# A change to a kernel

A Trainium2 kernel in Tile. Each change is traced through the code before it is run; then its result is given, and at the end why.

## The inputs

From the reference program:

~~~python
D_MODEL = 2048
BATCH = 1
SEQ = 256
DEPTH = 1
CTX_LEN = 256
GRID_W = 64
Q_BLOCK = 128
ROPE_THETA = 10000.0
EPS = 1e-6
ADA_CHUNKS = 6
A_HEADS = 16
A_KV_HEADS = 4
A_HEAD_DIM = 128
B_HEADS = 8
B_HEAD_DIM = 64
B_V_DIM = 2 * B_HEAD_DIM
A_Q = A_HEADS * A_HEAD_DIM
A_KV = A_KV_HEADS * A_HEAD_DIM
B_QK = B_HEADS * 2 * B_HEAD_DIM
B_V = B_HEADS * B_V_DIM
KV_WIDTH = 2 * A_KV + B_QK + B_V
IN_WIDTH = KV_WIDTH + A_Q + B_QK + 2 * D_MODEL
D_FF = -(-8 * D_MODEL // (3 * 256)) * 256
kernel_name = "hybrid_gqa_diffattn_prefix_dit_block"
_drawn_inputs = setup_inputs
def setup_inputs(seed: int = 0) -> dict:
    key = jax.random.key(seed)
    ks = jax.random.split(key, 24)
    f32 = jnp.float32
    L = DEPTH
    def w(k, shape, fan_in, s=1.0):
        return jax.random.normal(k, shape, f32) * (s * fan_in ** -0.5)
    def gain(k, shape):
        return 1.0 + 0.05 * jax.random.normal(k, shape, f32)
    return {
        'x': jax.random.normal(ks[0], (BATCH, SEQ, D_MODEL), f32),
        'c': jax.random.normal(ks[1], (BATCH, D_MODEL), f32),
        'ctx': jax.random.normal(ks[2], (BATCH, CTX_LEN, D_MODEL), f32),
        'c_ctx': jax.random.normal(ks[3], (D_MODEL,), f32),
        'w_ada': w(ks[4], (L, D_MODEL, ADA_CHUNKS * D_MODEL), D_MODEL, 0.5),
        'b_ada': 0.02 * jax.random.normal(ks[5], (L, ADA_CHUNKS * D_MODEL), f32),
        'norm1_g': gain(ks[6], (L, D_MODEL)),
        'w_in': w(ks[7], (L, D_MODEL, IN_WIDTH), D_MODEL),
        'q_norm_a': gain(ks[8], (L, A_HEAD_DIM)),
        'k_norm_a': gain(ks[9], (L, A_HEAD_DIM)),
        'q_norm_b': gain(ks[10], (L, B_HEAD_DIM)),
        'k_norm_b': gain(ks[11], (L, B_HEAD_DIM)),
        'lam_q1': 0.1 * jax.random.normal(ks[12], (L, B_HEAD_DIM), f32),
        'lam_k1': 0.1 * jax.random.normal(ks[13], (L, B_HEAD_DIM), f32),
        'lam_q2': 0.1 * jax.random.normal(ks[14], (L, B_HEAD_DIM), f32),
        'lam_k2': 0.1 * jax.random.normal(ks[15], (L, B_HEAD_DIM), f32),
        'subln_g': gain(ks[16], (L, B_V_DIM)),
        'w_br_a': w(ks[17], (L, A_Q, D_MODEL), A_Q),
        'w_br_b': w(ks[18], (L, B_V, D_MODEL), B_V),
        'w_out': w(ks[19], (L, D_MODEL, D_MODEL), D_MODEL),
        'norm2_g': gain(ks[20], (L, D_MODEL)),
        'w_ff_gate': w(ks[21], (L, D_MODEL, D_FF), D_MODEL),
        'w_ff_up': w(ks[22], (L, D_MODEL, D_FF), D_MODEL),
        'w_ff_down': w(ks[23], (L, D_FF, D_MODEL), D_FF),
    }
def setup_inputs(seed=0):
    import zlib
    import numpy as np
    out = dict(_drawn_inputs(seed))
    spreads = {}
    factors = {'norm1_g': 8.0,
     'q_norm_a': 8.0,
     'k_norm_a': 8.0,
     'q_norm_b': 8.0,
     'k_norm_b': 8.0,
     'lam_q1': 8.0,
     'lam_k1': 4.166,
     'lam_q2': 64.0,
     'lam_k2': 8.0,
     'subln_g': 7.505,
     'norm2_g': 3.681}
    for name, (base, spread) in spreads.items():
        noise = np.random.default_rng([zlib.crc32(name.encode()), seed]).standard_normal(out[name].shape)
        drawn = base * np.exp(spread * noise) if base else spread * noise
        out[name] = __import__('jax').numpy.asarray(drawn.astype(out[name].dtype))
    for name, factor in factors.items():
        out[name] = (out[name] * factor).astype(out[name].dtype)
    return out
~~~

## The kernel

This version passes the check below. Parts that the changes do not touch are left out, as marked.

~~~python
import math
from contextlib import ExitStack, nullcontext
import numpy as np
import concourse.bass as bass
import concourse.tile as tile
from concourse import mybir
from concourse._compat import with_exitstack
from concourse.masks import make_identity
F32 = mybir.dt.float32
F32R = mybir.dt.float32r
AF = mybir.ActivationFunctionType
ALU = mybir.AluOpType
AX = mybir.AxisListType
P = 128
D = 2048
NKT = D // P
SEQ = 256
CTX = 256
GRID_W = 64
ROPE_THETA = 10000.0
EPS = 1e-6
AH, AKV, AD = 16, 4, 128
BH, BD, BV = 8, 64, 128
KVW = 3072
# ... lines 25 to 28 left out
DFF = 5632
LAM_INIT = 0.8 - 0.6 * math.exp(-0.3 * 0)
CG = 512
WK = 2
WRAW = 7
BIG = 15
WHI = 3
WLO = 3
TURN = 3
TURN2 = 5
STEPS = ((0, 1), (1, 1), (2, 2), (4, 4), (8, 4), (12, 4))
@with_exitstack
def hybrid_block(ctx: ExitStack, tc: tile.TileContext, t: dict, out: bass.AP):
    nc = tc.nc
    big = ctx.enter_context(tc.tile_pool(name="big", bufs=BIG))
    wp = ctx.enter_context(tc.tile_pool(name="wp", bufs=3))
    tab = ctx.enter_context(tc.tile_pool(name="tab", bufs=1))
    scr = ctx.enter_context(tc.tile_pool(name="scr", bufs=2))
    sm = ctx.enter_context(tc.tile_pool(name="sm", bufs=4))
    dram = ctx.enter_context(tc.tile_pool(name="dram", bufs=1, space=bass.MemoryType.DRAM))
    psum = ctx.enter_context(tc.tile_pool(name="psum", bufs=2, space=bass.MemoryType.PSUM))
    def big_tile(name, dt=F32):
        return big.tile([P, 2048], dt, tag="big", name=name)
    def mm_ps(name="mm"):
        return psum.tile([P, CG], F32, tag="mm", bufs=4, name=name)
    def tp_ps(name="tp"):
        return psum.tile([P, CG], F32, tag="tp", bufs=2, name=name)
    def s_ps(name="s"):
        return psum.tile([P, CG], F32, tag="s", bufs=2, name=name)
    def scratch(name, n=CG, dt=F32, tag="scr", bufs=3):
        return scr.tile([P, n], dt, tag=tag, bufs=bufs, name=name)
    def small(name, n):
        return sm.tile([P, n], F32, tag=f"sm{n}", name=name)
    ident = tab.tile([P, P], F32, name="ident")
    make_identity(nc, ident)
    neghalf = tab.tile([P, 8], F32, name="neghalf")
    nc.gpsimd.memset(neghalf, -0.5)
    ones = tab.tile([P, 32], F32, name="ones")
    nc.gpsimd.memset(ones, 1.0)
    cst = scratch("cst", CG, tag="sq", bufs=2).rearrange("p (k m) -> p k m", m=32)
    nc.gpsimd.memset(cst, 0.0)
    head = scratch("head", P)[0:80, :]
    nc.sync.dma_start(out=head, in_=t["head"])
    warm = small("warm", 1)
    nc.scalar.activation(out=warm, in_=neghalf[:, 0:1], func=AF.Silu)
    sums = tab.tile([P, 24], F32, name="sums")
    ssq, r_tok = sums[:, 0:16].rearrange("p (i q) -> p i q", i=4), sums[:, 20:24]
    nc.gpsimd.memset(sums, EPS)
    tok_in = {}
    def load_tokens(src, i):
        tok_in[i] = big_tile(f"tok{i}")
        for h in range(2):
            nc.sync.dma_start(out=tok_in[i][:, h * 2 * CG:(h + 1) * 2 * CG],
                              in_=src[0, i % 2 * P:(i % 2 + 1) * P, h * 2 * CG:(h + 1) * 2 * CG])
    load_tokens(t["x"], 2)
    nc.scalar.activation(out=head[0:32, :], in_=head[0:32, :], func=AF.Silu)
    hps = tp_ps("hps")
    nc.tensor.transpose(out=hps[:, 0:80], in_=head, identity=ident[0:80, 0:80])
    nc.vector.tensor_copy(out=cst[:, :, 0:2], in_=hps[:, 0:32].rearrange("p (w k) -> p k w", w=2))
    vt = tab.tile([P, 80], F32, name="vt")
    nc.vector.tensor_copy(out=vt, in_=hps[:, 0:80])
    sc = vt[:, 0:32].rearrange("p (w k) -> p w k", w=2)
    bada = vt[:, 32:64]
    g1 = vt[:, 64:80]
    last_pow = []
    def rstd_of(ss, n, dim, name, by=1.0):
        r = small(name, n)
        nc.vector.tensor_scalar(out=r, in0=ss, scalar1=by / dim, scalar2=EPS * by, op0=ALU.mult, op1=ALU.add)
        last_pow.append(nc.gpsimd.tensor_tensor(out=r, in0=r, in1=neghalf[:, 0:n], op=ALU.pow))
        return r
    def squares_act(i, c0=CG, c1=3 * CG, late=None):
        mid = tok_in[i][:, c0:c1]
        with tc.issue_after(late.ins) if late else nullcontext():
            nc.scalar.activation(out=mid, in_=mid, func=AF.Square, scale=D ** -0.5, accum_out=ssq[:, i, 0:1])
    def squares_dve(i, parts=(0, 3), late=None):
        with tc.issue_after(late.ins) if late else nullcontext():
            for n, q in enumerate(parts):
                src = tok_in[i][:, q * CG:(q + 1) * CG]
                dst = src if q else scratch("junk", tag="p", bufs=4)
                held = nc.vector.scalar_tensor_tensor(out=dst, in0=src, scalar=1.0 / D, in1=src, op0=ALU.mult, op1=ALU.mult,
                                                      accum_out=ssq[:, i, 1 + n:2 + n])
        return held
    def row_norm(i):
        r = r_tok[:, i:i + 1]
        nc.vector.tensor_reduce(out=r, in_=ssq[:, i, :], axis=AX.X, op=ALU.add)
        last_pow.append(nc.gpsimd.tensor_tensor(out=r, in0=r, in1=neghalf[:, 0:1], op=ALU.pow))
        xt = tok_in[i][:, 0:P]
        nc.vector.tensor_scalar(out=xt, in0=xt, scalar1=r, scalar2=None, op0=ALU.mult)
    r_of = []
    def spread_rstd():
        r_all = big_tile("r_all")[:, 0:4 * P].rearrange("p (i c) -> p i c", i=4)
        r_of.append(r_all)
        diag = scratch("diag")
        nc.vector.tensor_tensor(out=diag.rearrange("p (i c) -> p i c", i=4), in0=ident.unsqueeze(1).to_broadcast([P, 4, P]),
                                in1=r_tok.unsqueeze(2).to_broadcast([P, 4, P]), op=ALU.mult)
        ps = tp_ps("r_all")
        for g in range(4):
            nc.tensor.matmul(ps[32 * g:32 * g + 32, :], lhsT=ones, rhs=diag, start=True, stop=True)
        nc.scalar.copy(out=r_all, in_=ps.rearrange("p (i c) -> p i c", i=4))
    tok_t = {}
    def load_turned(q):
        tok_t[q] = big_tile(f"tok_t{q}").rearrange("p (i k c) -> p i k c", i=4, c=P)
        k0 = 1 if q == 0 else 0
        for i, nm in ((2, "x_t"), (0, "ctx_t")):
            nc.sync.dma_start(out=tok_t[q][:, i:i + 2, k0:], in_=t[nm][q].rearrange("p i (k c) -> p i k c", c=P)[:, :, k0:])
    def small_loads():
        kept = tab.tile([P, BV + AD + BD], F32, name="kept")
        nc.sync.dma_start(out=kept, in_=t["kept"].partition_broadcast(P).rearrange("p l d -> p (l d)"))
        used = scratch("used", 4 * BD + AD + BD, tag="p", bufs=4)
        nc.sync.dma_start(out=used, in_=t["used"].partition_broadcast(P).rearrange("p l d -> p (l d)"))
        turns_in = scratch("cs", 2 * AD + 2 * BD, tag="p", bufs=4)
        nc.sync.dma_start(out=turns_in, in_=t["rope"])
        lamv = used[:, 0:4 * BD].rearrange("p (i c) -> p i c", i=4)
        gains = {"ka": kept[:, BV:BV + AD], "kb": kept[:, BV + AD:], "qa": used[:, 4 * BD:4 * BD + AD], "qb": used[:, 4 * BD + AD:]}
        cosin = {"a": turns_in[:, 0:2 * AD].rearrange("p (i w c) -> p i w c", i=2, w=2),
                 "b": turns_in[:, 2 * AD:].rearrange("p (i w c) -> p i w c", i=2, w=2)}
        return lamv, kept[:, 0:BV], gains, cosin
    rope = {}
    neglam = sums[:, 8:9]
    def tables():
        for br, hd in (("a", AD), ("b", BD)):
            half = hd // 2
            for qk in ("q", "k"):
                g, tb = gains[qk + br], tab.tile([P, 2, 2, hd], F32, name=f"rp_{qk}{br}")
                for i in range(2):
                    for w in range(2):
                        for h in range(2):
                            nc.gpsimd.tensor_tensor(out=tb[:, i, w, h * half:(h + 1) * half], in0=cosin[br][:, i, w, :],
                                                    in1=g[:, h * half:(h + 1) * half], op=ALU.mult)
                rope[qk + br] = tb
    def lambdas():
        nc.vector.tensor_scalar(out=gsub, in0=gsub, scalar1=1.0 - LAM_INIT, scalar2=None, op0=ALU.mult)
        nc.vector.tensor_tensor(out=lamv[:, 0:2, :], in0=lamv[:, 0:2, :], in1=lamv[:, 2:4, :], op=ALU.mult)
        lam = small("lam", 2)
        nc.vector.tensor_reduce(out=lam, in_=lamv[:, 0:2, :], axis=AX.X, op=ALU.add)
        nc.scalar.activation(out=lam, in_=lam, func=AF.Exp)
        nc.vector.tensor_tensor(out=neglam, in0=lam[:, 1:2], in1=lam[:, 0:1], op=ALU.subtract)
        nc.vector.tensor_scalar(out=neglam, in0=neglam, scalar1=-LAM_INIT, scalar2=None, op0=ALU.add)
    last_hi, last_lo = [], []
    def load_raw(r0, c0, n=2):
        raw = wp.tile([P, WK, CG], F32, tag="wraw", bufs=WRAW, name="wraw")
        nc.sync.dma_start(out=raw[:, 0:n], in_=w_in[r0:r0 + P, c0:c0 + n * CG].rearrange("p (k c) -> p k c", c=CG))
        return raw
    def load_pair(r0, c0):
        return split_w(load_raw(r0, c0), WK)
    def load_w(src, r0, c0, nk=WK, in_big=False):
        raw = wp.tile([P, WK, CG], F32, tag="wraw", bufs=WRAW, name="wraw")
        nc.sync.dma_start(out=raw[:, 0:nk], in_=src[r0:r0 + nk * P, c0:c0 + CG].rearrange("(k p) c -> p k c", p=P))
        return split_w(raw, nk, in_big)
    def split_w(raw, nk, in_big=False, late=None):
        if in_big:
            both = big_tile("wbig", F32R).rearrange("p (h k c) -> p h k c", h=2, c=CG)
            hi, lo = both[:, 0], both[:, 1]
        else:
            hi = wp.tile([P, WK, CG], F32R, tag="whi", bufs=WHI, name="whi")
            lo = wp.tile([P, WK, CG], F32R, tag="wlo", bufs=WLO, name="wlo")
        with tc.issue_after(late[0].ins) if late else nullcontext():
            last_hi.append(nc.scalar.copy(out=hi[:, 0:nk], in_=raw[:, 0:nk]))
        with tc.issue_after(late[1].ins) if late else nullcontext():
            last_lo.append(nc.vector.tensor_tensor(out=lo[:, 0:nk], in0=raw[:, 0:nk], in1=hi[:, 0:nk].bitcast(F32), op=ALU.subtract))
        return hi, lo
    def mm3(ps, ah, al, wh, wl, first, last, skip=False):
        nc.tensor.matmul(ps, lhsT=ah, rhs=wh, start=first, stop=False, skip_group_check=skip)
        nc.tensor.matmul(ps, lhsT=ah, rhs=wl, start=False, stop=False, skip_group_check=skip)
        return nc.tensor.matmul(ps, lhsT=al, rhs=wh, start=False, stop=last, skip_group_check=skip)
    def split(hi, lo, src):
        nc.scalar.copy(out=hi, in_=src)
        return nc.vector.tensor_tensor(out=lo, in0=src, in1=hi.bitcast(F32), op=ALU.subtract)
    class Parts:
        def __init__(self, name, nkt):
            self.name, self.nkt, self.tiles = name, nkt, {}
        def tile4(self, g):
            if g not in self.tiles:
                self.tiles[g] = big_tile(f"{self.name}{g}", F32R).rearrange("p (h k c) -> p h k c", h=2, c=SEQ)
            return self.tiles[g]
        def at(self, kt, c0=0, n=SEQ):
            v = self.tile4(kt // 4)
            return v[:, 0, kt % 4, c0:c0 + n], v[:, 1, kt % 4, c0:c0 + n]
        def four(self, g, c0=0, n=SEQ):
            v = self.tile4(g)
            return v[:, 0, :, c0:c0 + n], v[:, 1, :, c0:c0 + n]
    w_in = t["w_in"][0]
    w_ada = t["w_ada"][0]
    xT = Parts("xT", NKT)
    acc = {}
    for nm, n in (("ka", 1), ("va", 1), ("kb", 2), ("vb", 2)):
        acc[nm] = [big_tile(f"{nm}{i}") for i in range(n)]
    kv_of = [("ka", 0), ("va", 0), ("kb", 0), ("kb", 1), ("vb", 0), ("vb", 1)]
    def ada_cond(k0, nk):
        ncol = nk * P
        kk = 2 * CG // ncol
        n0 = k0 * P * 2 * D // (P * 2 * CG)
        mod = []
        for part in range(2):
            aps = s_ps("ada")
            held = []
            for q in range(0, NKT, kk):
                wt = wp.tile([P, 2 * CG], F32, tag="wraw", bufs=WRAW, name="wada").rearrange("p (k c) -> p k c", c=ncol)
                nc.sync.dma_start(out=wt, in_=t["ada_t"][n0].rearrange("p (k c) -> p k c", c=ncol))
                n0 += 1
                held += [(q + j, wt[:, j, :]) for j in range(kk)]
                last = q + kk == NKT
                if len(held) < 4 * kk and not last:
                    continue
                for k, rhs in held:
                    g = k % 4
                    last_pe[0] = nc.tensor.matmul(aps[32 * g:32 * g + 32, 0:ncol], lhsT=cst[:, k, :], rhs=rhs, start=(k < 4), stop=(k >= NKT - 4))
                held = []
                if last:
                    asb = scratch("asb")
                    last_asb.append(nc.scalar.copy(out=asb[:, 0:ncol], in_=aps[:, 0:ncol]))
                yield None
                if last:
                    atp = tp_ps("atp")
                    for j in range(nk):
                        nc.tensor.transpose(out=atp[:, j * P:(j + 1) * P], in_=asb[:, j * P:(j + 1) * P], identity=ident)
                    m = small(f"mod{part}", 8)
                    mv = m[:, 0:2 * nk].rearrange("p (j w) -> p j w", w=2)
                    nc.vector.tensor_reduce(
                        out=mv, in_=atp[:, 0:ncol].rearrange("p (j g m) -> p j m g", g=4, m=32)[:, :, 0:2, :],
                        axis=AX.X, op=ALU.add)
                    nc.vector.tensor_tensor(out=mv, in0=mv,
                                            in1=bada[:, part * NKT + k0: part * NKT + k0 + nk].unsqueeze(2).to_broadcast([P, nk, 2]), op=ALU.add)
                    mod.append(mv)
        shift, scale = mod
        nc.vector.scalar_tensor_tensor(out=scale, in0=scale, scalar=1.0,
                                       in1=g1[:, k0:k0 + nk].unsqueeze(2).to_broadcast([P, nk, 2]), op0=ALU.add, op1=ALU.mult)
        cond_of[k0] = (shift, scale)
    last_pe, last_asb = [None], []
    cond_of = {}
    cT_of = {}
    def modulated(k0, nk):
        shift, scale = cond_of[k0]
        cT = big_tile("cT", F32R).rearrange("p (h k c) -> p h k c", h=2, c=CTX)
        cT_of[k0] = cT
        for w in range(2):
            for j in range(0, nk, 2):
                hx = scratch("hx")
                m = min(2, nk - j)
                kt, i0 = k0 + j, 2 - 2 * w
                v, k = (xT.tile4(kt // 4), kt % 4) if w == 0 else (cT, j)
                for jj in range(m):
                    z = hx[:, jj * SEQ:(jj + 1) * SEQ]
                    s_c, b_c = scale[:, j + jj, w:w + 1], shift[:, j + jj, w:w + 1]
                    nc.vector.scalar_tensor_tensor(out=z.rearrange("p (i c) -> p i c", i=2), in0=tok_t[kt // 4][:, i0:i0 + 2, kt % 4 + jj, :],
                                                   scalar=s_c, in1=r_of[0][:, i0:i0 + 2, :], op0=ALU.mult, op1=ALU.mult)
                    hi, lo = [v[:, x, k + jj, :] for x in range(2)]
                    nc.scalar.activation(out=hi, in_=z, func=AF.Identity, bias=b_c)
                    nc.vector.scalar_tensor_tensor(out=lo, in0=z, scalar=b_c, in1=hi.bitcast(F32), op0=ALU.add, op1=ALU.subtract)
                yield None
    firsts, last_first, first_hi = {}, [], []
    def keep_busy(n):
        idle = mm_ps("idle")
        with tc.issue_after(last_pe[0].ins):
            for _ in range(n):
                nc.tensor.transpose(out=idle[:, 0:P], in_=ident, identity=ident)
    turned_first = {}
    def turn_first(tok):
        turned_first[tok] = tp_ps("xtp")[:, 0:P]
        last_pe[0] = nc.tensor.transpose(out=turned_first[tok], identity=ident, in_=tok_in[tok][:, 0:P])
    def mod_first(tok):
        k0, nk = steps[0]
        shift, scale = cond_of[k0]
        w, c0 = (0, (tok - 2) * P) if tok >= 2 else (1, tok * P)
        if k0 not in cT_of:
            cT_of[k0] = big_tile("cT", F32R).rearrange("p (h k c) -> p h k c", h=2, c=CTX)
        tp = turned_first[tok]
        hx = scratch("hx")[:, 0:P]
        v = xT.tile4(0) if w == 0 else cT_of[k0]
        hi, lo = [v[:, x, 0, c0:c0 + P] for x in range(2)]
        first_hi.append(nc.scalar.activation(out=hi, in_=tp, func=AF.Identity, scale=scale[:, 0, w:w + 1], bias=shift[:, 0, w:w + 1]))
        nc.vector.tensor_scalar(out=hx, in0=tp, scalar1=scale[:, 0, w:w + 1], scalar2=shift[:, 0, w:w + 1], op0=ALU.mult, op1=ALU.add)
        last_first.append(nc.vector.tensor_tensor(out=lo, in0=hx, in1=hi.bitcast(F32), op=ALU.subtract))
        firsts[tok] = hi, lo
    def kv_first(tok, cgs):
        hi, lo = firsts[tok]
        ps = {cg: mm_ps() for cg in cgs}
        for cg in cgs:
            wh, wl = ws0[cg]
            nc.tensor.matmul(ps[cg], lhsT=hi, rhs=wh, start=True, stop=False)
            nc.tensor.matmul(ps[cg], lhsT=lo, rhs=wh, start=False, stop=False)
        for cg in cgs:
            last_pe[0] = nc.tensor.matmul(ps[cg], lhsT=hi, rhs=ws0[cg][1], start=False, stop=True)
        for cg in cgs:
            nm, idx = kv_of[cg]
            dst = acc[nm][idx][:, tok * CG:(tok + 1) * CG]
            if cg in (0, 4):
                nc.vector.tensor_copy(out=dst, in_=ps[cg])
            else:
                nc.scalar.copy(out=dst, in_=ps[cg])
    paired = {}
    def kv_group(k0, nk, cg, first=False):
        nm, idx = kv_of[cg]
        toks = (2, 3, 0, 1)
        ps = {}
        for tok in toks:
            ps[tok] = mm_ps()
        by = 1 if first else WK
        order = [(j, tok) for jj in range(0, nk, by) for tok in toks for j in range(jj, min(jj + by, nk))]
        wt = {}
        for n, (j, tok) in enumerate(order):
            if j // WK not in wt:
                if nk > 1:
                    wt[j // WK] = load_w(w_in, (k0 + j) * P, cg * CG, WK)
                else:
                    if cg % 2 == 0:
                        two = load_pair(k0 * P, cg * CG) if cg else load_w(w_in, k0 * P, 0, 1)
                        paired.update({cg + x: [h[:, x:x + 1] for h in two] for x in range(2)})
                    wt[0] = paired[cg]
            wh, wl = wt[j // WK]
            if tok >= 2:
                ah, al = xT.at(k0 + j, (tok - 2) * P, P)
            else:
                s0 = max(k for k in cT_of if k <= k0 + j)
                ah, al = [cT_of[s0][:, x, k0 + j - s0, tok * P:(tok + 1) * P] for x in range(2)]
            mm3(ps[tok], ah, al, wh[:, j % WK], wl[:, j % WK], j == 0, j == nk - 1)
            if j == nk - 1:
                dst = acc[nm][idx][:, tok * CG:(tok + 1) * CG]
                if first:
                    nc.scalar.copy(out=dst, in_=ps[tok])
                else:
                    nc.vector.tensor_tensor(out=dst, in0=ps[tok], in1=dst, op=ALU.add)
            if (n + 1) % (4 if first else 8) == 0 and n + 1 < len(order):
                yield None
        yield None
    def ada_pieces(a, chunk):
        for kt, hf in [(kt, hf) for kt in range(NKT) for hf in range(2)]:
            wt = wp.tile([P, 1024], F32, tag="wraw", bufs=WRAW, name="wada2")
            nc.sync.dma_start(out=wt, in_=w_ada[kt * P:(kt + 1) * P, chunk * D + hf * 1024: chunk * D + (hf + 1) * 1024])
            dst = a[:, hf * 1024:(hf + 1) * 1024]
            yield None
            with tc.issue_after(last_lo[-1].ins):
                if kt == 0:
                    nc.vector.tensor_scalar(out=dst, in0=wt, scalar1=sc[:, 0, 0:1], scalar2=None, op0=ALU.mult)
                else:
                    nc.vector.scalar_tensor_tensor(out=dst, in0=wt, scalar=sc[:, 0, kt:kt + 1], in1=dst, op0=ALU.mult, op1=ALU.add)
    row_d = dram.tile([4, 4, CG], F32, name="row_d")
    def rows_of(n, name):
        r = scratch(name)
        nc.gpsimd.dma_start(out=r, in_=t["rows"][n])
        return r
    def ada_row(a, i, sb, gr=None):
        ps = s_ps("adac")
        for g in range(4):
            nc.tensor.matmul(ps[32 * g:32 * g + 32, :], lhsT=ones, rhs=a[:, g * CG:(g + 1) * CG], start=True, stop=True)
        nc.vector.tensor_tensor(out=sb, in0=ps, in1=sb, op=ALU.add)
        if gr is not None:
            nc.vector.scalar_tensor_tensor(out=sb, in0=sb, scalar=1.0, in1=gr, op0=ALU.add, op1=ALU.mult)
        nc.gpsimd.dma_start(out=row_d[i], in_=sb.rearrange("(g m) c -> g m c", m=32)[:, 0, :])
    def ada_everywhere(name, i):
        a = big_tile(name)
        nc.gpsimd.dma_start(out=a, in_=row_d[i].rearrange("(l g) c -> l (g c)", l=1).partition_broadcast(P).rearrange("p l d -> p (l d)"))
        return a
    def norm_rope(src, br, qk, tok):
        hd = AD if br == "a" else BD
        nh = CG // hd
        half = hd // 2
        sq = scratch("sq", tag="sq", bufs=2)
        nc.scalar.activation(out=sq, in_=src, func=AF.Square)
        ss = small("ss", nh)
        nc.vector.tensor_reduce(out=ss, in_=sq.rearrange("p (h d) -> p h d", d=hd), axis=AX.X, op=ALU.add)
        r = rstd_of(ss, nh, hd, "rstd", hd if qk == "q" else 1.0)
        s3 = src.rearrange("p (h d) -> p h d", d=hd)
        o = scratch("nr", tag="nr", bufs=2)
        o3 = o.rearrange("p (h d) -> p h d", d=hd)
        if tok is None:
            nc.vector.tensor_tensor(out=o3, in0=s3, in1=gains["k" + br].unsqueeze(1).to_broadcast([P, nh, hd]), op=ALU.mult)
        else:
            tb = rope[qk + br]
            nc.vector.tensor_tensor(out=o3, in0=s3, in1=tb[:, tok, 0, :].unsqueeze(1).to_broadcast([P, nh, hd]), op=ALU.mult)
            b3 = sq.rearrange("p (h d) -> p h d", d=hd)
            nc.vector.tensor_tensor(out=b3, in0=s3, in1=tb[:, tok, 1, :].unsqueeze(1).to_broadcast([P, nh, hd]), op=ALU.mult)
            nc.vector.tensor_tensor(out=o3[:, :, 0:half], in0=o3[:, :, 0:half], in1=b3[:, :, half:hd], op=ALU.subtract)
            nc.vector.tensor_tensor(out=o3[:, :, half:hd], in0=o3[:, :, half:hd], in1=b3[:, :, 0:half], op=ALU.add)
        nc.vector.tensor_tensor(out=o3, in0=o3, in1=r.unsqueeze(2).to_broadcast([P, nh, hd]), op=ALU.mult)
        return o
    kT = {}
    def keys(br, idx):
        kT[br, idx] = [big_tile(f"k{br}T{idx}", F32R).rearrange("p (h k) -> p h k", h=4) for _ in range(2)]
        held = None
        for tok in (0, 1, 2, 3, None):
            if tok is not None:
                o = norm_rope(acc["k" + br][idx][:, tok * CG:(tok + 1) * CG], br, "k", None if tok < 2 else tok - 2)
            if held:
                h_o, h_tok = held
                tp = tp_ps("ktp")
                for h in range(4):
                    nc.tensor.transpose(out=tp[:, h * P:(h + 1) * P], in_=h_o[:, h * P:(h + 1) * P], identity=ident)
                dst = [k[:, :, h_tok * P:(h_tok + 1) * P] for k in kT[br, idx]]
                src = tp.rearrange("p (h q) -> p h q", h=4)
                split(*dst, src)
            held = None if tok is None else (o, tok)
            yield None
    v_a = []
    def values_a():
        va = acc["va"][0]
        hi, lo = big_tile("vah", F32R), big_tile("val", F32R)
        v_a.extend(v.rearrange("p (t c) -> p t c", c=CG) for v in (hi, lo))
        for tok in range(4):
            sl = slice(tok * CG, (tok + 1) * CG)
            split(hi[:, sl], lo[:, sl], va[:, sl])
            yield None
    a_done = []
    def keys_a():
        yield from keys("a", 0)
        yield from values_a()
        a_done.append(True)
    def take(gen, n):
        for _ in range(n):
            if next(gen, gen) is gen:
                return
    def drain(gen):
        for _ in gen:
            pass
    def ada_later():
        for i, chunk in enumerate((2, 4, 3)):
            a = big_tile(f"ada{chunk}")
            rows = []
            for n, _ in enumerate(ada_pieces(a, chunk)):
                if n == 2 * NKT - 3:
                    rows.append(rows_of(i, "adac_sb"))
                if n == 2 * NKT - 2 and chunk == 4:
                    rows.append(rows_of(4, "adac_g"))
                yield None
            ada_row(a, i, *rows)
    late = []
    def after(n, fn):
        late.append([n, fn])
    def tick():
        for e in list(late):
            e[0] -= 1
            if e[0] <= 0:
                late.remove(e)
                e[1]()
    def flush():
        while late:
            late.pop(0)[1]()
    BATCH = ((), (1, 4), (0, 1, 2, 3), (0, 1, 2, 3), (0, 1, 2, 3), ())
    steps = STEPS
    squares_act(2)
    squares_dve(2)
    row_norm(2)
    turn_first(2)
    keep_busy(6)
    drain(ada_cond(*steps[0]))
    ws0 = {}
    def hold(cg, late=None):
        n = 2 if cg else 1
        wh, wl = split_w(raws[cg], n, late=late)
        for j in range(n):
            ws0[cg + j] = wh[:, j], wl[:, j]
    raws = {cg: load_raw(0, cg * CG) for cg in (2, 4)}
    load_tokens(t["x"], 3)
    raws[0] = load_raw(0, 0, 1)
    for tok in (0, 1):
        load_tokens(t["ctx"], tok)
    keep_busy(6)
    mod_first(2)
    hold(2, (last_asb[-1], last_first[-1]))
    hold(4, (first_hi[-1], squares_dve(3, (0,), last_lo[-1])))
    squares_act(3, CG, 4 * CG, last_hi[-1])
    kv_first(2, (2, 3))
    kv_first(2, (4, 5))
    keep_busy(4)
    for tok, todo in ((3, ((2, (0,)), (3, (2, 3)), (3, (4, 5)), (3, (0,)))),
                      (0, ((0, (2, 3)), (0, (4, 5)), (0, (0,)))), (1, ((1, (2, 3)), (1, (4, 5)), (1, (0,))))):
        if tok < 2:
            squares_act(tok, late=last_hi[-1])
            squares_dve(tok, late=last_lo[-1])
        row_norm(tok)
        with tc.issue_after(last_pe[0].ins):
            turn_first(tok)
        mod_first(tok)
        if tok == 3:
            hold(0, (first_hi[-1], last_first[-1]))
        for of in todo:
            kv_first(*of)
    group_1 = kv_group(0, 2, 1, True)
    next(group_1)
    load_turned(0)
    spread_rstd()
    drain(ada_cond(*steps[1]))
    drain(modulated(*steps[1]))
    later = ada_later()
    later_keys = iter(())
    for si, (k0, nk) in enumerate(steps):
        if si == 0:
            continue
        last = si == len(steps) - 1
        nxt = iter(()) if last else ada_cond(*steps[si + 1])
        mod = iter(()) if last else modulated(*steps[si + 1])
        if 2 <= si < 5:
            load_turned(si - 1)
        if si == 2:
            lamv, gsub, gains, cosin = small_loads()
        if si == 4:
            with tc.issue_after(last_lo[-1].ins):
                lambdas()
            tables()
        if last:
            later_keys = keys("b", 0)
        for n, cg in enumerate((1, 2, 3, 0, 4, 5) if si == 1 else (2, 3, 0, 4, 5, 1)):
            for half, _ in enumerate(group_1 if si == 1 and cg == 1 else kv_group(k0, nk, cg)):
                if half == 0 and n in BATCH[si]:
                    take(nxt, 1)
                if si == 3 and n >= 4:
                    take(later, 2)
                elif si > 3:
                    take(later, 1)
                if last and n > 0:
                    take(later_keys, 1)
            if n >= 4:
                drain(nxt)
                take(mod, 2)
        drain(mod)
    def project(src, hl, nkt, c0, evac, kt0=0, side=None, head=1, tail=1, hook=None, in_big=(), wt=None, halves=False):
        ps = [mm_ps() for _ in range(2)]
        nt = nkt // WK
        order = [(i, tk) for i in range(nt) for tk in range(2)]
# ... lines 548 to 550 left out
        wt = {} if wt is None else wt
        for n, (i, tk) in enumerate(order):
            if i not in wt:
                wt[i] = load_w(src, i * WK * P, c0, in_big=i in in_big)
            wh, wl = wt[i]
            cols = (slice(0, CG),)
            if halves and n + 1 == len(order):
                cols = (slice(0, CG // 2), slice(CG // 2, CG))
            for c in cols:
                for j in range(WK):
                    k = i * WK + j
                    ah, al = hl.at(kt0 + k, tk * P, P)
                    mm3(ps[tk][:, c], ah, al, wh[:, j, c], wl[:, j, c], k == 0, k == nkt - 1, c.start > 0)
                if len(cols) > 1:
                    evac(tk, ps[tk], c)
            if len(cols) == 1 and i == nt - 1 and (tail > 1 or tk == 1):
                for x in ([tk] if tail > 1 else range(2)):
                    evac(x, ps[x])
# ... lines 569 to 577 left out
    def o_raw(h, n=1):
        if h // 8 not in o_tiles:
            o_tiles[h // 8] = big_tile(f"o{h // 8}")
        return o_tiles[h // 8][:, h % 8 * SEQ:(h % 8 + n) * SEQ]
    def o_parts(g):
        hi, lo = oT.four(g)
        split(hi, lo, o_raw(g * 4, 4).rearrange("p (k c) -> p k c", k=4))
    def softmax(sp):
        mx = small("mx", 1)
        nc.vector.tensor_reduce(out=mx, in_=sp, axis=AX.X, op=ALU.max, negate=True)
        p = scratch("p", tag="p", bufs=4)
        rs = small("rs", 1)
        nc.scalar.activation(out=p, in_=sp, func=AF.Exp, bias=mx, accum_out=rs)
        nc.vector.reciprocal(out=rs, in_=rs)
        return p, rs
    def q_evac(qT, br):
        def norm(tk, ps):
            o = norm_rope(ps, br, "q", tk)
            def turn():
                tp = tp_ps("qtp")
                for h in range(4):
                    nc.tensor.transpose(out=tp[:, h * P:(h + 1) * P], in_=o[:, h * P:(h + 1) * P], identity=ident)
                src = tp.rearrange("p (h q) -> p h q", h=4)
                split(qT[:, 0, :, tk * P:(tk + 1) * P], qT[:, 1, :, tk * P:(tk + 1) * P], src)
            after(5, turn)
        def f(tk, ps):
            if tk == 0:
                norm(tk, ps)
            else:
                after(2, lambda: norm(tk, ps))
        return f
    q_of = {}
    def q_group(br, grp):
        qT = big_tile("qT", F32R).rearrange("p (h k c) -> p h k c", h=2, c=SEQ)
        q_of[br, grp] = qT
        return project(w_in, xT, NKT, (QA0 if br == "a" else QB0) + grp * CG, q_evac(qT, br), side=side_work)
    def front(br, u):
        grp, hh = unit(br, u)
        qT = q_of[br, grp]
        pr = []
        if br == "a":
            for i in range(2):
                sp = s_ps()
                kh, kl = [k[:, grp, :] for k in kT["a", 0]]
                qh, ql = [qT[:, x, hh, i * P:(i + 1) * P] for x in range(2)]
                mm3(sp, qh, ql, kh, kl, True, True)
                p, rs = softmax(sp)
                nc.scalar.mul(out=p, in_=p, mul=rs)
                pr.append(p)
            return pr
        tk = u % 2
        sps = [s_ps() for _ in range(2)]
        for n, (x, y) in enumerate(((0, 0), (0, 1), (1, 0))):
            for i in range(2):
                rows = slice(i * BD, (i + 1) * BD)
                nc.tensor.matmul(sps[i], lhsT=qT[rows, x, hh, tk * P:(tk + 1) * P], rhs=kT["b", grp][y][rows, hh, :],
                                 start=(n == 0), stop=(n == 2))
        for i in range(2):
            pr.append(softmax(sps[i]))
        (p0, r0), (p1, r1) = pr
        nc.vector.tensor_tensor(out=r1, in0=r1, in1=neglam, op=ALU.mult)
        nc.scalar.mul(out=p1, in_=p1, mul=r1)
        nc.vector.scalar_tensor_tensor(out=p0, in0=p0, scalar=r0, in1=p1, op0=ALU.mult, op1=ALU.add)
        return [p0]
    pair, last_o = [], []
    def back(br, u, pr):
# ... lines 644 to 648 left out
        else:
            pT = scratch("pT", tag="pTb", bufs=2).rearrange("p (k c) -> p k c", k=4)
        for i, p in enumerate(pr):
            tp = tp_ps("ptp")
            for kt in range(4):
                nc.tensor.transpose(out=tp[:, kt * P:(kt + 1) * P], in_=p[:, kt * P:(kt + 1) * P], identity=ident)
            src = tp.rearrange("p (k q) -> p k q", k=4)
            if br == "a":
                c0 = hh % 2 * SEQ + i * P
                split(*[x[:, :, c0:c0 + P] for x in pT], src)
            else:
                nc.scalar.copy(out=pT, in_=src)
        yield None
        if br == "a" and hh % 2 == 0:
            return
        op = tp_ps("o")
        if br == "a":
            for kt in range(4):
                vh, vl = [v[:, kt, grp * AD:(grp + 1) * AD] for v in v_a]
                mm3(op, vh, vl, pT[0][:, kt, :], pT[1][:, kt, :], kt == 0, kt == 3)
            last_o.append(nc.scalar.copy(out=o_raw(grp * 4 + hh - 1, 2), in_=op))
            return
        vb = acc["vb"][grp].rearrange("p (t c) -> p t c", c=CG)
        tk = u % 2
        on = scratch("on", BV, tag="on", bufs=2)
# ... lines 674 to 682 left out
        tp = tp_ps("otp")
        nc.tensor.transpose(out=tp[:, 0:P], in_=on, identity=ident)
        nc.scalar.copy(out=o_raw(AH + grp * 4 + hh)[:, tk * P:(tk + 1) * P], in_=tp[:, 0:P])
    def unit(br, u):
        return (u // 4, u % 4) if br == "a" else (u // 8, u // 2 % 4)
    gate_d = dram.tile([2, 2, P, D], F32, name="gate_d")
    prod_d = dram.tile([2, P, D], F32, name="prod_d")
    def to_dram(dst, cg):
        def f(tk, ps):
            g = scratch("gate")
            nc.scalar.copy(out=g, in_=ps)
            nc.gpsimd.dma_start(out=dst[tk, :, cg * CG:(cg + 1) * CG], in_=g)
        return f
# ... lines 696 to 698 left out
    def side_work():
        if next(chores[-1], chores[-1]) is chores[-1] and not quiet:
            turns[0] += 1
            take(later, 1 if turns[0] % (3 if a_done else 2) else 0)
# ... lines 703 to 730 left out
    def on():
        for w in list(work):
            if next(w, w) is w:
                work.remove(w)
# ... lines 735 to 762 left out
    for _ in fill:
# ... lines 764 to 766 left out
    for cg in range(4):
# ... lines 768 to 783 left out
        def gated(tk, ps):
            g = gs[tk]
            nc.vector.tensor_tensor(out=g, in0=ps, in1=g, op=ALU.mult)
            nc.vector.tensor_tensor(out=m[tk], in0=m[tk], in1=g, op=ALU.add)
            after(2 + tk, turn(tk))
        def turn(tk, cg=cg, m=m):
            def f():
                tp = tp_ps("mtp")
                for j in range(4):
                    nc.tensor.transpose(out=tp[:, j * P:(j + 1) * P], in_=m[tk][:, j * P:(j + 1) * P], identity=ident)
                hi, lo = mT.four(cg, tk * P, P)
                split(hi, lo, tp.rearrange("p (h q) -> p h q", h=4))
            return f
        gates = load_gated()
        for k, _ in enumerate(project(w_bra, oT, AH, cg * CG, gated)):
# ... lines 799 to 810 left out
    x2_d = dram.tile([2, P, D], F32, name="x2_d")
    def row_piece(name, i, cg):
        r = scratch(name, tag="p", bufs=4)
        nc.gpsimd.dma_start(out=r, in_=row_d[i, cg:cg + 1, :].partition_broadcast(P).rearrange("p l d -> p (l d)"))
        return r
# ... lines 816 to 827 left out
            def scaled():
                nc.vector.tensor_tensor(out=xn[tk][:, cg * CG:(cg + 1) * CG], in0=y, in1=s2, op=ALU.mult)
# ... lines 830 to 854 left out
    def first_weights(xs, in_big, behind):
        for x in xs:
            raw = wp.tile([P, WK, CG], F32, tag="wraw", bufs=WRAW, name="wraw")
            nc.sync.dma_start(out=raw, in_=w_g[x * WK * P:(x + 1) * WK * P, 0:CG].rearrange("(k p) c -> p k c", p=P))
            first_w[x] = split_w(raw, WK, in_big, behind)
    def tail_hook(i, tk):
        last = NKT // WK - 1
        if i == last:
            if tk == 0:
                first_weights(range(3), True, (last_hi[-3], last_lo[-3]))
            take(norm2_of[tk], 1)
            if tk == 0:
                first_weights((3,), False, (last_hi[-1], last_lo[-1]))
        if tk == 1 and i >= last - 1:
            take(norm2_of[0], 2)
            if i == last - 1:
                first_weights((4, 5), False, (last_hi[-1], last_norm[-1]))
    def head_hook(i, tk):
        if tk == 0 and i >= NKT // WK - 2:
            take(norm2_of[1], 2)
    for cg in range(4):
        drain(project(w_out, mT, NKT, cg * CG, out_evac(cg), **(dict(tail=TURN2, hook=tail_hook, in_big=(6, 7)) if cg == 3 else {})))
    NFT = DFF // P
    fT = Parts("fT", NFT)
    turn_d = dram.tile([2 * (DFF // CG), P, CG], F32, name="turn_d")
    def turned(src, dst_hi, dst_lo, cg, tk):
        part = scratch("fpart", tag="nr", bufs=2)
        nc.vector.transpose(out=part, in_=src)
        whole = scratch("fturn", tag="sq", bufs=2)
        held = turn_d[2 * cg + tk]
        nc.gpsimd.dma_start(out=held, in_=part)
        blocks = held.rearrange("(a i) (k b j) -> b i k a j", a=4, k=4, b=4)
        for b in range(4):
            nc.gpsimd.dma_start(out=whole[32 * b:32 * b + 32].rearrange("p (k a j) -> p k a j", k=4, a=4), in_=blocks[b])
        after(10 + 2 * tk, lambda: split(dst_hi, dst_lo, whole.rearrange("p (k q) -> p k q", k=4)))
    for cg in range(DFF // CG):
# ... lines 891 to 894 left out
        def g_evac(tk, ps):
            nc.scalar.activation(out=act[tk], in_=ps, func=AF.Silu)
        def u_evac(tk, ps):
            nc.vector.tensor_tensor(out=act[tk], in0=ps, in1=act[tk], op=ALU.mult)
            turned(act[tk], *fT.four(cg, tk * P, P), cg, tk)
# ... lines 900 to 910 left out
    for cg in range(4):
        xr = {}
        def d_evac(tk, ps, c=slice(0, CG)):
            if tk not in xr:
                xr[tk] = scratch("xr2", tag="p", bufs=4)
                nc.gpsimd.dma_start(out=xr[tk], in_=x2_d[tk, :, cg * CG:(cg + 1) * CG])
            y = scratch("y")[:, c]
            c0, c1 = cg * CG + c.start, cg * CG + c.stop
            nc.vector.tensor_tensor(out=y, in0=ps[:, c], in1=a5[:, c0:c1], op=ALU.mult)
            nc.vector.tensor_tensor(out=y, in0=y, in1=xr[tk][:, c], op=ALU.add)
            (nc.sync if cg == 3 else nc.gpsimd).dma_start(out=out[0, tk * P:(tk + 1) * P, c0:c1], in_=y)
        drain(project(w_d, fT, NFT, cg * CG, d_evac, tail=TURN if cg == 3 else 1, halves=cg == 3))
_INS = ["x", "c", "ctx", "c_ctx", "w_ada", "b_ada", "norm1_g", "w_in", "q_norm_a", "k_norm_a", "q_norm_b", "k_norm_b",
        "lam_q1", "lam_k1", "lam_q2", "lam_k2", "subln_g", "w_br_a", "w_br_b", "w_out", "norm2_g",
        "w_ff_gate", "w_ff_up", "w_ff_down"]
def _rope_table(head_dim):
    n = head_dim // 4
    f = (np.float32(ROPE_THETA) ** (-np.arange(n, dtype=np.float32) / np.float32(n))).astype(np.float32)
    rows = SEQ // GRID_W
    row = np.repeat(np.arange(rows, dtype=np.float32), GRID_W)
    col = np.tile(np.arange(GRID_W, dtype=np.float32), rows)
    ang = np.concatenate([row[:, None] * f, col[:, None] * f], axis=-1).astype(np.float32)
    return np.stack([np.cos(ang), np.sin(ang)], axis=1).astype(np.float32)
def kernel(**inputs):
# ... lines 935 to 952 left out
    for k0, nk in STEPS:
        kk = 8 // nk
# ... lines 955 to 957 left out
    for name, a in given.items():
        arrays[f"in_{name}_dram"] = a
        t[name] = nc.dram_tensor(f"in_{name}_dram", a.shape, mybir.dt.from_np(a.dtype), kind="ExternalInput").ap()
    out = nc.dram_tensor("out_0_dram", (1, SEQ, D), F32, kind="ExternalOutput").ap()
# ... lines 962 to 966 left out
~~~

## The check

Each version is built for the chip and then run in the instruction-level simulator with its race detector on. The run must end, and the outputs must be finite and agree with the reference within bounds. A version can fail by a data race, a semaphore race, a deadlock, NaN or inf, wrong values, a read of memory that it has not written, or a refusal by the build. The simulator fills memory that was never written with NaN and refuses most reads of bytes that still belong to an earlier tile. Tile gives a tile its slot at its first write; tiles of one tag take their slots in the order in which the code first writes them, while other ready work may be reordered; a deadlock over slots is found when the kernel is built.

## Change 1, to the kernel above

~~~diff
--- before.py
+++ after.py
@@ -96,10 +96,10 @@
         nc.vector.tensor_scalar(out=r, in0=ss, scalar1=by / dim, scalar2=EPS * by, op0=ALU.mult, op1=ALU.add)
         last_pow.append(nc.gpsimd.tensor_tensor(out=r, in0=r, in1=neghalf[:, 0:n], op=ALU.pow))
         return r
-    def squares_act(i, c0=CG, c1=3 * CG, late=None):
+    def squares_act(i, c0=CG, c1=3 * CG, late=None, to=0):
         mid = tok_in[i][:, c0:c1]
         with tc.issue_after(late.ins) if late else nullcontext():
-            nc.scalar.activation(out=mid, in_=mid, func=AF.Square, scale=D ** -0.5, accum_out=ssq[:, i, 0:1])
+            nc.scalar.activation(out=mid, in_=mid, func=AF.Square, scale=D ** -0.5, accum_out=ssq[:, i, to:to + 1])
     def squares_dve(i, parts=(0, 3), late=None):
         with tc.issue_after(late.ins) if late else nullcontext():
             for n, q in enumerate(parts):
@@ -122,8 +122,9 @@
         nc.vector.tensor_tensor(out=diag.rearrange("p (i c) -> p i c", i=4), in0=ident.unsqueeze(1).to_broadcast([P, 4, P]),
                                 in1=r_tok.unsqueeze(2).to_broadcast([P, 4, P]), op=ALU.mult)
         ps = tp_ps("r_all")
-        for g in range(4):
-            nc.tensor.matmul(ps[32 * g:32 * g + 32, :], lhsT=ones, rhs=diag, start=True, stop=True)
+        square = scratch("square", P, tag="nr", bufs=2)
+        nc.gpsimd.memset(square, 1.0)
+        nc.tensor.matmul(ps, lhsT=square, rhs=diag, start=True, stop=True)
         nc.scalar.copy(out=r_all, in_=ps.rearrange("p (i c) -> p i c", i=4))
     tok_t = {}
     def load_turned(q):
@@ -228,11 +229,12 @@
                 n0 += 1
                 held += [(q + j, wt[:, j, :]) for j in range(kk)]
                 last = q + kk == NKT
-                if len(held) < 4 * kk and not last:
+                if nk > 1 and len(held) < 4 * kk and not last:
                     continue
                 for k, rhs in held:
                     g = k % 4
-                    last_pe[0] = nc.tensor.matmul(aps[32 * g:32 * g + 32, 0:ncol], lhsT=cst[:, k, :], rhs=rhs, start=(k < 4), stop=(k >= NKT - 4))
+                    with tc.issue_after(last_pe[0].ins) if k0 == 1 and k == held[0][0] else nullcontext():
+                        last_pe[0] = nc.tensor.matmul(aps[32 * g:32 * g + 32, 0:ncol], lhsT=cst[:, k, :], rhs=rhs, start=(k < 4), stop=(k >= NKT - 4))
                 held = []
                 if last:
                     asb = scratch("asb")
@@ -284,8 +286,9 @@
                 nc.tensor.transpose(out=idle[:, 0:P], in_=ident, identity=ident)
     turned_first = {}
     def turn_first(tok):
-        turned_first[tok] = tp_ps("xtp")[:, 0:P]
-        last_pe[0] = nc.tensor.transpose(out=turned_first[tok], identity=ident, in_=tok_in[tok][:, 0:P])
+        turned_first[tok] = [tp_ps("xtp")[:, 0:P] for _ in range(2)]
+        for tp in turned_first[tok]:
+            last_pe[0] = nc.tensor.transpose(out=tp, identity=ident, in_=tok_in[tok][:, 0:P])
     def mod_first(tok):
         k0, nk = steps[0]
         shift, scale = cond_of[k0]
@@ -296,19 +299,16 @@
         hx = scratch("hx")[:, 0:P]
         v = xT.tile4(0) if w == 0 else cT_of[k0]
         hi, lo = [v[:, x, 0, c0:c0 + P] for x in range(2)]
-        first_hi.append(nc.scalar.activation(out=hi, in_=tp, func=AF.Identity, scale=scale[:, 0, w:w + 1], bias=shift[:, 0, w:w + 1]))
-        nc.vector.tensor_scalar(out=hx, in0=tp, scalar1=scale[:, 0, w:w + 1], scalar2=shift[:, 0, w:w + 1], op0=ALU.mult, op1=ALU.add)
+        first_hi.append(nc.scalar.activation(out=hi, in_=tp[0], func=AF.Identity, scale=scale[:, 0, w:w + 1], bias=shift[:, 0, w:w + 1]))
+        nc.vector.tensor_scalar(out=hx, in0=tp[1], scalar1=scale[:, 0, w:w + 1], scalar2=shift[:, 0, w:w + 1], op0=ALU.mult, op1=ALU.add)
         last_first.append(nc.vector.tensor_tensor(out=lo, in0=hx, in1=hi.bitcast(F32), op=ALU.subtract))
         firsts[tok] = hi, lo
     def kv_first(tok, cgs):
         hi, lo = firsts[tok]
         ps = {cg: mm_ps() for cg in cgs}
-        for cg in cgs:
-            wh, wl = ws0[cg]
-            nc.tensor.matmul(ps[cg], lhsT=hi, rhs=wh, start=True, stop=False)
-            nc.tensor.matmul(ps[cg], lhsT=lo, rhs=wh, start=False, stop=False)
-        for cg in cgs:
-            last_pe[0] = nc.tensor.matmul(ps[cg], lhsT=hi, rhs=ws0[cg][1], start=False, stop=True)
+        for n, (x, y) in enumerate(((hi, 0), (lo, 0), (hi, 1)) if tok == 2 else ((hi, 0), (hi, 1), (lo, 0))):
+            for cg in cgs:
+                last_pe[0] = nc.tensor.matmul(ps[cg], lhsT=x, rhs=ws0[cg][y], start=(n == 0), stop=(n == 2))
         for cg in cgs:
             nm, idx = kv_of[cg]
             dst = acc[nm][idx][:, tok * CG:(tok + 1) * CG]
@@ -486,15 +486,17 @@
     mod_first(2)
     hold(2, (last_asb[-1], last_first[-1]))
     hold(4, (first_hi[-1], squares_dve(3, (0,), last_lo[-1])))
-    squares_act(3, CG, 4 * CG, last_hi[-1])
+    squares_act(3, CG, 2 * CG, last_hi[-1])
+    squares_act(3, 2 * CG, 4 * CG, last_hi[-1], 2)
     kv_first(2, (2, 3))
     kv_first(2, (4, 5))
     keep_busy(4)
-    for tok, todo in ((3, ((2, (0,)), (3, (2, 3)), (3, (4, 5)), (3, (0,)))),
+    ada_1 = ada_cond(*steps[1])
+    for tok, todo in ((3, ((3, (2, 3)), (3, (4, 5)), (2, (0,)), (3, (0,)))),
                       (0, ((0, (2, 3)), (0, (4, 5)), (0, (0,)))), (1, ((1, (2, 3)), (1, (4, 5)), (1, (0,))))):
         if tok < 2:
-            squares_act(tok, late=last_hi[-1])
-            squares_dve(tok, late=last_lo[-1])
+            squares_act(tok, CG, 4 * CG, (last_hi, first_hi)[tok][-1])
+            squares_dve(tok, (0,), (last_lo, last_first)[tok][-1])
         row_norm(tok)
         with tc.issue_after(last_pe[0].ins):
             turn_first(tok)
@@ -503,11 +505,13 @@
             hold(0, (first_hi[-1], last_first[-1]))
         for of in todo:
             kv_first(*of)
+            if tok == 0 or of == (1, (2, 3)):
+                take(ada_1, 1)
     group_1 = kv_group(0, 2, 1, True)
     next(group_1)
     load_turned(0)
     spread_rstd()
-    drain(ada_cond(*steps[1]))
+    drain(ada_1)
     drain(modulated(*steps[1]))
     later = ada_later()
     later_keys = iter(())
~~~

### Trace

1. The diff, hunk by hunk.
 - `squares_act` gains `to=0`, which picks the column of `ssq[:, i, :]` for `accum_out`.
 - `spread_rstd`: four 32-column matmuls against `ones` become one matmul against a new `square` [128,128] tile (tag "nr", bufs 2), filled by `nc.gpsimd.memset`.
 - `ada_cond`: for `nk == 1` each 8-chunk load goes to the PE at once; for `k0 == 1` the first matmul of each batch sits under `issue_after(last_pe[0].ins)`.
 - `turn_first`: two PSUM tiles (tag "tp") and two transposes instead of one.
 - `mod_first`: ScalarE reads `tp[0]`, VectorE reads `tp[1]`.
 - `kv_first`: order of the three products per bank.
 - Main sequence: squares of token 3 split over columns 0 and 2; tokens 0 and 1 split differently; `todo` reordered; `ada_1` taken piecemeal inside the loop and drained later.

2. `ssq` columns. Does every column that `row_norm` sums hold something? `nc.gpsimd.memset(sums, EPS)` fills all 24. Token 3: ScalarE writes column 0 (512:1024) and column 2 (1024:2048), VectorE writes column 1 (0:512), column 3 keeps EPS. The ranges cover 2048 once. Tokens 0 and 1: column 0 holds 512:2048, column 1 holds 0:512, columns 2 and 3 hold EPS, so 2e-6 instead of 1e-6 beside a mean square near 1. That is what token 3 had before, and it is negligible. `tok_in[i][:, 0:P]` is not squared in place, because for `q == 0` the destination is `junk`.

3. `square`. Who writes it before the matmul? The memset, on a SBUF tile, which GpSimd may write. The matmul output is `ps` [128,512] fp32, one 2 KiB bank; row m receives the column sum of `diag`, the same value the four quadrant matmuls gave. Tag "nr" already exists at 512 columns, so there is no growth. Closed.

4. `ada_cond` batching. For `steps[0] = (0, 1)`: ncol 128, kk 8, q = 0 and 8. At q = 0, k = 0..7: k = 0..3 start quadrants 0..3, k = 4..7 add; at q = 8, k = 8..11 add and k = 12..15 stop. The Trainium skill's PSUM page gives the zero region as bank times written quadrants, so the four groups in one bank do not clear each other. The group stays open over a yield, but `aps` is its own "s" tile. `last_pe[0]` starts as None; is `.ins` reached on None? The conditional expression evaluates it only for `k0 == 1`, by which time `turn_first(2)` has set it. Other steps keep the old condition.

5. Takes of `ada_1`. Yields: two per part, four in all. In the loop, token 3 gives none, token 0 gives three, and `of == (1, (2, 3))` gives one: four. `drain(ada_1)` then runs the second part's "atp", and `cond_of[1]` is set before `drain(modulated(*steps[1]))`. Four extra "wraw" loads precede those of `group_1`; the four oldest slots belonged to `steps[0]`'s weights, whose matmuls are long issued. No cycle there.

6. `turn_first`, and the slots of tag "tp". `tp_ps` has `tag="tp", bufs=2`; with mm 4 and s 2 all eight banks are taken, so two slots is all there is. The main sequence is `squares_act(2)`, `squares_dve(2)`, `row_norm(2)`, `turn_first(2)`, `keep_busy(6)`, `drain(ada_cond(*steps[0]))`, and only after that `mod_first(2)`. First writes under "tp", in code order:
 - `hps`, read by the copies to `cst` and `vt`, then free;
 - xtp number 1 for token 2, slot B;
 - xtp number 2 for token 2, slot A once `hps` is released;
 - "atp" of part 0 in `ada_cond(0, 1)`: needs a slot, and both hold xtp tiles.
 
 Question: can either xtp be released before "atp" is written? The only reader of `tp[0]` is `nc.scalar.activation(out=hi, in_=tp[0], ... scale=scale[:, 0, w:w + 1], bias=shift[:, 0, w:w + 1])`; the only reader of `tp[1]` is the `tensor_scalar` with the same `scale` and `shift`. Each tile is released after its reader.

7. Where do those `scale` and `shift` come from? `shift, scale = cond_of[k0]` with k0 = 0, and `cond_of[0]` is `mod`, whose values come from `nc.vector.tensor_reduce(out=mv, in_=atp[...])`. So the reader of xtp needs the reduce, the reduce needs the transposes into "atp", and those need a slot that only the reader of xtp frees. The circle is closed by data, not by timing.

8. Is there a way out? Before the change token 2 held one slot, and the two "atp" tiles cycled through the other, so the sequence drained. Could "atp" be written ahead of the second xtp? Tiles of one tag are first written in code order, and both transposes of `turn_first(2)` precede `ada_cond`. The "idle" tile of `keep_busy` is under "mm" and frees nothing here. The slice `[:, 0:P]` does not help either: a PSUM tile is padded to a bank and both come from `tp_ps`.

9. The later calls, for completeness. Tokens 3, 0 and 1 call `turn_first(tok)` with `mod_first(tok)` directly after it, and `cond_of[0]` already known, so both slots would free normally; "atp" of `ada_1` comes after `mod_first(0)`. Only the first call straddles an `ada_cond`.

10. `kv_first`. Each bank sees n = 0 start and n = 2 stop; the three products are hi·wh, lo·wh and hi·wl in either order: for token 2 (hi,0),(lo,0),(hi,1), otherwise (hi,0),(hi,1),(lo,0). The same sum. `ws0[0]` is filled by `hold(0, ...)` before the `todo` loop of token 3, and `kv_first(2, (0,))` still comes after it. `(last_hi, first_hi)[tok][-1]` indexes lists already filled. Nothing wrong.

11. The left-out parts (`project`, `back`, `kernel` and the others) come after this point or only prepare inputs; they do not bear on the first "tp" slots.

12. Weighing. The arithmetic and ordering changes close. The one fault is certain on every schedule: token 2's two "xtp" tiles occupy both slots of tag "tp" while the modulation that would release them waits for "atp" under the same tag. The forecast is that slot allocation finds the cycle while the kernel is built, and the version fails as a deadlock.

Verdict before the run: it deadlocks (chance of passing: 3 in 100).

### Result

The version deadlocked.

~~~text
DeadlockException: Deadlock detected!
Tile atp_149 (needed by I-150, InstMatmult from kernel.py::246) is waiting for a slot of tag 'tp' of pool 'psum' (bufs=2); all of that tag's slots are held by xtp_115, xtp_116.
Tile wraw_426 (needed by I-427, InstDMACopy from kernel.py::177) is waiting for a slot of tag 'wraw' (without tag= or offset=, a tile's tag is its name) of pool 'wp' (bufs=7); all of that tag's slots are held by wada_318, wada_338, wada_361, wada_395, wraw_183, wraw_185, wraw_190.
If the tiles on a line above must be live at the same time, raise bufs= for their tag or give some of them another tag.
  line 966, in kernel: with tile.TileContext(nc) as tc:
~~~

## Trying a fix

Steps 6 to 8 found it: `xtp_115` and `xtp_116` are token 2's pair in both "tp" slots, and `atp_149` is the first conditioning transpose. The `wraw_426` line is `group_1`'s load, queued behind the same stall. Token 2's second copy needs another tag.

~~~diff
--- before.py
+++ after.py
@@ -287,5 +287,5 @@
     turned_first = {}
     def turn_first(tok):
-        turned_first[tok] = [tp_ps("xtp")[:, 0:P] for _ in range(2)]
+        turned_first[tok] = [make("xtp")[:, 0:P] for make in (tp_ps, mm_ps if tok == 2 else tp_ps)]
         for tp in turned_first[tok]:
             last_pe[0] = nc.tensor.transpose(out=tp, identity=ident, in_=tok_in[tok][:, 0:P])
~~~

Token 2 again holds one "tp" slot, so both "atp" tiles can cycle through the other. Its second copy takes one of four "mm" slots; only the two "idle" tiles are written there before `mod_first(2)` frees it, and every `kv_first` comes later. The seven "wraw" slots then drain in order. PSUM stays at eight banks. The remaining risk is a fault in the later `ada_1` schedule that this stall hid. Chance of passing: 90 in 100.

The patched version passed the check.

The run confirms that the patch cures the fault: the version builds and passes in the simulator, and it was not run on a chip. Both transposes and the separate banks for ScalarE and VectorE stay. Given up is one "mm" slot until `mod_first(2)` has read it. The later `turn_first` calls need no mending, since `mod_first` follows each directly. The change's other hunks ran only together, so none is proven alone.

## Why change 1 failed

The check states that tiles of one tag are first written in code order. A slot is free again only after the last use of its tile. While a tile waits for a reader that needs a value computed through a later tile of that tag, a slot must therefore be left for that later tile.

On a chip. The build stops while the instructions are being ordered, so no program exists and nothing reaches a chip.

The trace in hindsight. Steps 6 to 8 decided it, and they hold: two slots taken, readers that depend on `atp`, and `atp` later in code order.

Recounted: eight banks as 4 + 2 + 2; four yields of `ada_1`, taken as three for token 0 and one for token 1; seven "wraw" loads before `ada_1`, four of them `steps[0]`'s weights. The first build had placed `ada_1`'s four loads, as step 5 expects, and with the circle gone the later load of `group_1` found its slot too.

Nothing rested on left-out lines.

To carry over. When a change makes a step hold more tiles of a tag, in PSUM or in SBUF, list that tag's first writes in code order up to the reader that frees them. Check whether that reader needs a value computed through a later tile of the same tag for which no slot is left.
